# A change to a kernel

A Trainium2 kernel in Tile. Each change is traced through the code before it is run; then its result is given, and at the end why.

## The inputs

From the reference program:

~~~python
D_MODEL = 2048
BATCH = 1
SEQ = 256
DEPTH = 2
N_META = 16
BLOCK = 128
FRONT_PAD = (-N_META) % BLOCK
N_A_LAYERS = DEPTH // 2
N_B_LAYERS = DEPTH - N_A_LAYERS
RWKV_HEAD = 64
RWKV_HEADS = D_MODEL // RWKV_HEAD
LORA_DECAY = 96
LORA_ICLR = 96
LORA_VRES = 64
LORA_GATE = 256
SB_HEAD = 128
SB_HEADS = D_MODEL // SB_HEAD
D_FF = -(-8 * D_MODEL // (3 * 256)) * 256
RMS_EPS = 1e-6
GN_EPS = 64e-5
kernel_name = 'hybrid_rwkv7_stickbreaking_yoco'
_drawn_inputs = setup_inputs
def setup_inputs(seed: int = 0) -> dict:
    key = jax.random.key(seed)
    ks = iter(jax.random.split(key, 48))
    f32 = jnp.float32
    def nrm(shape, scale):
        return jax.random.normal(next(ks), shape, f32) * scale
    def unif(shape, lo, hi):
        return jax.random.uniform(next(ks), shape, f32, lo, hi)
    D, F, NA, NB = D_MODEL, D_FF, N_A_LAYERS, N_B_LAYERS
    d_in = D ** -0.5
    d_out = D ** -0.5 * (2 * DEPTH) ** -0.5
    return {
        'x': nrm((BATCH, SEQ, D), 1.0),
        'meta_tokens': nrm((N_META, D), 1.0),
        'mix_norm_g': 1.0 + nrm((DEPTH, D), 0.02),
        'ffn_norm_g': 1.0 + nrm((DEPTH, D), 0.02),
        'ffn_w_gate': nrm((DEPTH, D, F), d_in),
        'ffn_w_up': nrm((DEPTH, D, F), d_in),
        'ffn_w_down': nrm((DEPTH, F, D), F ** -0.5 * (2 * DEPTH) ** -0.5),
        'rwkv_mu': unif((NA, 6, D), 0.0, 1.0),
        'rwkv_w_r': nrm((NA, D, D), d_in),
        'rwkv_w_k': nrm((NA, D, D), d_in),
        'rwkv_w_v': nrm((NA, D, D), d_in),
        'rwkv_w_o': nrm((NA, D, D), d_out),
        'rwkv_dec_w0': unif((NA, D), -6.0, -1.0),
        'rwkv_dec_w1': nrm((NA, D, LORA_DECAY), d_in),
        'rwkv_dec_w2': nrm((NA, LORA_DECAY, D), 0.1 * LORA_DECAY ** -0.5),
        'rwkv_a_w0': nrm((NA, D), 0.1),
        'rwkv_a_w1': nrm((NA, D, LORA_ICLR), d_in),
        'rwkv_a_w2': nrm((NA, LORA_ICLR, D), 0.1 * LORA_ICLR ** -0.5),
        'rwkv_g_w1': nrm((NA, D, LORA_GATE), d_in),
        'rwkv_g_w2': nrm((NA, LORA_GATE, D), LORA_GATE ** -0.5),
        'rwkv_k_k': 0.85 + nrm((NA, D), 0.02),
        'rwkv_k_a': 1.0 + nrm((NA, D), 0.02),
        'rwkv_r_k': nrm((NA, RWKV_HEADS, RWKV_HEAD), 0.1),
        'rwkv_gn_w': 1.0 + nrm((NA, D), 0.02),
        'rwkv_gn_b': nrm((NA, D), 0.02),
        'rwkv_v_w0': 1.0 + nrm((NA - 1, D), 0.1),
        'rwkv_v_w1': nrm((NA - 1, D, LORA_VRES), d_in),
        'rwkv_v_w2': nrm((NA - 1, LORA_VRES, D), 0.1 * LORA_VRES ** -0.5),
        'kv_norm_g': 1.0 + nrm((D,), 0.02),
        'sb_w_k': nrm((D, D), d_in),
        'sb_w_v': nrm((D, D), d_in),
        'sb_k_gain': 1.0 + nrm((SB_HEAD,), 0.02),
        'sb_w_q': nrm((NB, D, D), d_in),
        'sb_q_gain': 1.0 + nrm((NB, SB_HEAD), 0.02),
        'sb_w_o': nrm((NB, D, D), d_out),
    }
def setup_inputs(seed=0):
    import zlib
    import numpy as np
    out = dict(_drawn_inputs(seed))
    spreads = {}
    factors = {'mix_norm_g': 5.106,
     'ffn_norm_g': 40.744,
     'rwkv_dec_w1': 64.0,
     'rwkv_dec_w2': 64.0,
     'rwkv_a_w0': 4.422,
     'rwkv_a_w1': 4.77,
     'rwkv_a_w2': 4.758,
     'rwkv_k_k': 200.0,
     'rwkv_k_a': 8.0,
     'rwkv_gn_w': 200.0,
     'rwkv_gn_b': 200.0,
     'kv_norm_g': 200.0,
     'sb_k_gain': 200.0,
     'sb_q_gain': 200.0,
     'rwkv_dec_w0': 3.689}
    for name, (base, spread) in spreads.items():
        noise = np.random.default_rng([zlib.crc32(name.encode()), seed]).standard_normal(out[name].shape)
        drawn = base * np.exp(spread * noise) if base else spread * noise
        out[name] = jnp.asarray(drawn.astype(out[name].dtype))
    for name, factor in factors.items():
        out[name] = (out[name] * factor).astype(out[name].dtype)
    return out
~~~

## The kernel

This version passes the check below. Parts that the changes do not touch are left out, as marked.

~~~python
# ... lines 1 to 5 stand in the diff
import concourse.tile as tile
from concourse import mybir
from concourse.bass_utils import run_bass_kernel_spmd
F32 = mybir.dt.float32
F32R = mybir.dt.float32r
AF = mybir.ActivationFunctionType
ALU = mybir.AluOpType
PSUM = bass.MemoryType.PSUM
D = 2048
NK = D // 128
META = 16
SEQ = 256
T = META + SEQ
F = 5632
NQ = 4
FB = F // 128 // NQ
HD = 64
C = 64
NCH = 4
RMS_EPS = 1e-6
GN_EPS = 64e-5
DEC_C = -math.exp(-0.5)
VEC = ["mu0", "mu1", "mu2", "mu3", "mu4", "mu5", "dec_w0", "a_w0", "k_k", "k_a", "r_k",
# ... lines 29 to 35 stand in the diff
NWX = 10
NSQ = 3
RSTEP = 4
NXL = 7
LEAD = 4
PSTEP = 8
NHEAD = 4
NTAIL = 2
NWARM = 8
KHEAD = 12
ASTRIDE = 2
ASTEP = 4
BUFS = {n: 2 for n in "ARV BK AR0 G An Tt X BV0 Tn Ys Rh S KV0 WV0 y bv hs rn".split()}
BUFS.update(bv=3, pe=6)
def _consts():
    cols = []
    pos = 0
    def put(name, a):
        nonlocal pos
        a = np.asarray(a, np.float32).reshape(128, -1)
        CONST[name] = (pos, a.shape[1])
        cols.append(a)
        pos += a.shape[1]
    p = np.arange(128)
    i64 = np.arange(64)
    blk = (p[:, None] // 64 == p[None, :] // 64).astype(np.float32)
# ... lines 62 to 71 left out
    i16 = np.arange(META)
    m0 = np.zeros((128, 2, META))
    for h in (0, 64):
        for r in (0, 32):
            m0[h + r:h + r + META, 0] = i16[:, None] < i16[None, :]
            m0[h + r:h + r + META, 1] = i16[:, None] <= i16[None, :]
# ... lines 78 to 89 left out
    reset[META::C] = 0
# ... lines 91 to 96 left out
    q = np.arange(SEQ) + META
# ... lines 98 to 112 left out
class Builder:
# ... lines 114 to 119 left out
    def dump(self, name, kt, ap):
        if name in self.dbg:
            n = ap.shape[1]
            self.nc.sync.dma_start(self.dbg[name][kt * 128:kt * 128 + ap.shape[0], :n], ap)
# ... lines 124 to 129 left out
    def vec(self, name, k):
        if name in VEC:
            i = VEC.index(name) * NK + k
            return self.vecs[:, i:i + 1]
        i = self.dvec[name] + k
        return self.dv[:, i:i + 1]
    def weights(self, src, nk, m):
        return [w for part in self.parts(src, nk, m) for w in part]
    def parts(self, src, nk, m):
        nc = self.nc
        step = max(1, 512 // m)
        for j0 in range(0, nk, 2 * step):
# ... lines 142 to 144 left out
            for k0 in range(j0, j1, step):
                k1 = min(j1, k0 + step)
                n = (k1 - k0) * m
# ... lines 148 to 151 left out
                    hi = self.whl.tile([128, n], F32R, name="whi", tag="whi")
                    lo = self.whl.tile([128, n], F32R, name="wlo", tag="wlo")
                part = raw[:, (k0 - j0) * m:(k1 - j0) * m]
                nc.scalar.copy(hi, part)
                nc.vector.tensor_tensor(lo, part, hi.bitcast(F32), ALU.subtract)
                yield [(hi[:, k * m:(k + 1) * m], lo[:, k * m:(k + 1) * m]) for k in range(k1 - k0)]
# ... lines 158 to 174 left out
    def scaled(self, dst, out, rs):
        V, n = self.nc.vector, dst.shape[1]
# ... lines 177 to 181 left out
        V.tensor_tensor(dst, out[:, :n], c, ALU.add)
        V.tensor_tensor(dst, dst, rs, ALU.mult)
    def added(self, h, out):
        n = h.shape[1]
        for c in range(0, out.shape[1], n):
            self.nc.vector.tensor_tensor(h, h, out[:, c:c + n], ALU.add)
# ... lines 188 to 190 left out
        hi = self.whl.tile([128, n], F32R, name="whi", tag="whi")
# ... lines 192 to 236 left out
    def build(self):
        tc, nc = self.tc, self.nc
        with ExitStack() as ctx:
            cp = ctx.enter_context(tc.tile_pool(name="cp", bufs=1))
            self.xs1 = ctx.enter_context(tc.tile_pool(name="xs1", bufs=NK))
            self.whl = ctx.enter_context(tc.tile_pool(name="whl", bufs=NWHL))
# ... lines 243 to 245 left out
            self.rstd_p = ctx.enter_context(tc.tile_pool(name="rstd", bufs=1))
            self.pmm = ctx.enter_context(tc.tile_pool(name="pmm", bufs=2, space=PSUM))
            self.pbank = ctx.enter_context(tc.tile_pool(name="pbank", bufs=1, space=PSUM))
# ... lines 249 to 257 left out
            with ExitStack() as c2:
# ... lines 259 to 261 left out
                self.tp = c2.enter_context(tc.tile_pool(name="tp", bufs=3))
                self.hp = c2.enter_context(tc.tile_pool(name="hp", bufs=NK))
                self.xs2 = c2.enter_context(tc.tile_pool(name="xs2b", bufs=NK))
                self.kr = c2.enter_context(tc.tile_pool(name="kr", bufs=NK))
# ... lines 266 to 275 left out
                self.ffn(1, META)
# ... lines 277 to 285 left out
    def vectors(self):
# ... lines 287 to 294 left out
        nc.vector.memset(self.dv[:, b + 4:b + 5], -math.log(2.0))
        self.lhalf = self.dv[:, b + 4:b + 5]
        self.eps = self.dv[:, b:b + 1]
        self.gneps = self.dv[:, b + 1:b + 2]
# ... lines 299 to 305 left out
        nc.vector.tensor_scalar(self.dv[:, 2 * NK:3 * NK], v16("k_a"), -1.0, 2.0,
                                ALU.mult, ALU.add)
# ... lines 308 to 310 left out
        nc.vector.tensor_scalar(self.dv[:, 3 * NK:9 * NK], self.vecs[:, 0:6 * NK], -1.0, 1.0,
                                ALU.mult, ALU.add)
# ... lines 313 to 318 left out
    def time_mix(self):
        tc, nc, a = self.tc, self.nc, self.a
        hid = self.tc.tile_pool(name="hid", bufs=1)
        self.hid_ctx = ExitStack()
# ... lines 323 to 326 left out
        self.kp = self.hid_ctx.enter_context(tc.tile_pool(name="kp", bufs=NK))
        self.dram = self.hid_ctx.enter_context(
            tc.tile_pool(name="dr", bufs=2, space=bass.MemoryType.DRAM))
        self.l2 = self.hid_ctx.enter_context(
            tc.tile_pool(name="l2", bufs=2, reuse_waits="tile"))
# ... lines 332 to 334 left out
        with ExitStack() as ctx:
            sp = ctx.enter_context(tc.tile_pool(name="sp", bufs=1, reuse_waits="tile"))
# ... lines 337 to 339 left out
            zero = sp.tile([128, 4, 2, 2, 64], F32, name="zero", tag="X", bufs=BUFS["X"])
            zero = zero.rearrange("p a b c t -> p (a b c t)")[:, :325]
            nc.gpsimd.memset(zero, 0.0)
            for i in range(2):
                st = {}
                for n, w in (("B0", 64), ("V0", 64), ("SC0", 128)):
                    st[n] = sp.tile([128, w], F32, name=f"{n}_{i}", tag=f"{n}_{i}")
# ... lines 347 to 352 left out
            self.blk = [sp.tile([128, 128], F32R, name="blk", tag=f"blk{i}") for i in range(2)]
            for t, n in zip(self.blk, ("blk", "blk64")):
                nc.scalar.copy(t, self.cst(n))
            self.P = sp.tile([128, 17 + 65 * NCH], F32, name="P", tag="P")
            nc.gpsimd.memset(self.P[:, 0:1], 1.0)
            nc.gpsimd.memset(self.P[:, 17:].rearrange("p (c t) -> p c t", t=65)[:, :, 0:1], 1.0)
            with tc.manual_schedule(engines={mybir.EngineType.PE, mybir.EngineType.SP}):
                self.scan(sp)
# ... lines 361 to 363 left out
    def prologue(self, hid):
        tc, nc, a = self.tc, self.nc, self.a
        V, A = nc.vector, nc.scalar
        with ExitStack() as ctx:
            x0 = ctx.enter_context(tc.tile_pool(name="x0", bufs=NK))
# ... lines 369 to 381 left out
            for k in range(0, NK, 2):
                sq = x0.tile([128, 2 * T], F32, name="sq", tag="hl")
                A.activation(sq, self.x2[k // 2], AF.Square)
                s2 = xtile()
                V.tensor_tensor(s2, sq[:, :T], sq[:, T:], ALU.add)
# ... lines 387 to 391 left out
            rn = self.rstd_p.tile([128, T], F32, name="rstdt", tag="rstdt")
            A.activation(r, ms, AF.Ln, bias=self.eps)
            A.activation(r, r, AF.Exp, scale=-0.5)
            V.tensor_tensor(rn, r, r, ALU.mult)
            V.scalar_tensor_tensor(rn, ms, RMS_EPS, rn, ALU.add, ALU.mult)
            V.scalar_tensor_tensor(rn, rn, -3.0, r, ALU.add, ALU.mult)
            def mixed(i, k, out):
                u = pt.tile([128, T], F32, name="u", tag="u", bufs=NSQ)
                A.mul(u, hn[k][:, :T], self.vec(f"mu{i}", k))
                V.scalar_tensor_tensor(out, hn[k][:, 1:], self.vec(f"om{i}", k), u, ALU.mult, ALU.add)
# ... lines 402 to 424 left out
            for k in range(NK):
                V.memset(hn[k][:, 0:1], 0.0)
                V.scalar_tensor_tensor(hn[k][:, 1:], xx[k], self.vec("mg0", k), rn, ALU.mult,
# ... lines 428 to 441 left out
            def key_out(m, ps):
                kt = self.kp.tile([128, T], F32, name="kt", tag="kp")
                A.copy(kt, ps)
                self.dump("k", m, kt)
                self.k.append(kt)
                s2 = xtile() if m < NK - 1 else self.rstd_p.tile([128, T], F32, name="s2",
                                                                 tag="rstdt")
                A.activation(s2, kt, AF.Square, scale=self.vec("k_k", m))
# ... lines 450 to 477 left out
            def key_norm(i, t):
                rk = hid.tile([32, T], F32, name="rk", tag="rk")
                t2 = self.rstd_p.tile([128, T], F32, name="kqr", tag="rstdt")[:32]
                A.activation(rk, t, AF.Ln)
                A.activation(rk, rk, AF.Exp, scale=-0.5)
                self.newton(rk, t, 0.0, t2)
                nc.sync.dma_start(self.rkd[16 * i:16 * i + 16], rk[:16])
# ... lines 485 to 497 left out
            def rest():
# ... lines 499 to 533 left out
                for j in range(2):
                    g = xtile()
                    A.activation(g, bk[5, j][:, :T], AF.Tanh, scale=0.5)
                    V.tensor_scalar(g, g, 0.5, 0.5, ALU.mult, ALU.add)
# ... lines 538 to 552 left out
        tick = 0
        p = 0
        while gens or p < NK:
            if p == NK and tail:
                gens.append(tail)
                tail = None
            if p < NK and tick >= p * stride:
                gens.append(make(p))
                p += 1
            for g in list(gens):
                if next(g, 0) == 0:
                    gens.remove(g)
            tick += 1
    def rstd_of(self, ms):
        nc = self.nc
        r = self.rstd_p.tile([128, T], F32, name="rstd", tag="rstd")
        n = ms.shape[1]
        t = self.rstd_p.tile([128, T], F32, name="rstdt", tag="rstdt")
        nc.scalar.activation(r[:, :n], ms, AF.Ln, bias=self.eps)
        nc.scalar.activation(r[:, :n], r[:, :n], AF.Exp, scale=-0.5)
        self.newton(r[:, :n], ms, RMS_EPS, t[:, :n])
        return r[:, :n]
    def newton(self, r, x, eps, t):
        V = self.nc.vector
        V.tensor_tensor(t, r, r, ALU.mult)
        V.scalar_tensor_tensor(t, x, eps, t, ALU.add, ALU.mult)
# ... lines 579 to 585 stand in the diff
        next(stream)
        def fill(k):
            left[0] += k
            while left[0] >= 1:
                left[0] -= 1
                next(stream, 0)
        def two(d):
            return [pairs[p] for p in (2 * d, 2 * d + 1)] if 0 <= d < NK // 2 else []
        def nth(x, i):
            return x[i] if x else None
        self.latest = None
        self.load_low(None, pairs[0])
        for d in range(-2, NK // 2):
            A, B, C, N = two(d), two(d + 1), two(d + 2), two(d + 3)
            f = fill if C else lambda k: fill(k * 7 / 8)
            self.split_low(nth(A, 0), nth(C, 0), self.latest)
            self.load_low(nth(A, 1), nth(C, 1))
            if d == -2:
                C[0].lora(4, 5)
                f(12)
                pop, head_sq, key_max, key_norm = self.late_keys
                head_sq(*pop())
                late = key_max(1)
                f(28)
                self.split_low(None, C[1], self.steps[-1])
                self.load_low(None, N[0])
                C[1].lora(0, 1)
                f(24)
                continue
            for x in A:
                x.states()
            for c in range(1, 5):
                for x in A:
                    x.step(c)
                if not B:
                    fill(1)
                elif c < 3:
                    B[c - 1].neg()
                elif c == 3:
                    if not A:
                        f(6)
                    for x in B:
                        x.chunk0()
            for x in B:
                x.scores()
            if B:
                self.diagonals(B)
            f(6 if A else 2)
            if B:
                B[0].bonus()
            for x in B:
                x.tokens()
            if A:
# ... lines 639 to 644 stand in the diff
                A[1].square()
# ... lines 646 to 670 stand in the diff
                x.left(16)
            f(5)
            if C:
                C[1].lora(0, 1)
            for x in B:
                x.right(16)
            f(5)
            for x in B:
                x.left(32)
            f(5)
            for x in B:
                x.right(32)
            if d == -1:
                key_norm(1, late)
            f(5)
            for x in B:
                x.apply()
            f(5)
            for x in B:
                x.trans()
            f(5)
        fill(100)
    def load_low(self, A, C):
        if not (A or C):
            return
        nc, a = self.nc, self.a
        self.low = self.l2.tile([128, 512], F32, name="w2", tag="w2", bufs=2)
        if C:
            p = C.p
            nc.sync.dma_start(self.low[:, :256], a["lora2"][p][:, :256])
            C.rn = C.t272("rn")
            nc.sync.dma_start(C.rn, self.rkd[2 * p:2 * p + 2].unsqueeze(1).to_broadcast([2, 64, T]))
        if A:
            nc.sync.dma_start(self.low[:, 256:], a["lora2"][A.p][:, 256:512])
    def split_low(self, A, C, after):
        c = slice(0 if C else 256, 512 if A else 256)
        h = self.l2.tile([128, 512], F32R, name="w2h", tag="w2h", bufs=1)
        l = self.l2.tile([128, 512], F32R, name="w2l", tag="w2l", bufs=1)
        hi = self.nc.scalar.copy(h[:, c], self.low[:, c])
        if after:
            nosync = mybir.DependencyInfo(mybir.DependencyClass.NoSync, mybir.DependencyReason.DATA)
            self.tc.add_manual_dep(hi.ins, after.ins.name, nosync,
                                   reason="weights that land late")
        self.nc.vector.tensor_tensor(l[:, c], self.low[:, c], h[:, c].bitcast(F32), ALU.subtract)
        for x, o, r in (C, 0, 96), (A, 256, 128):
            if x:
                x.w2 = [(h[:r, i:i + 128], l[:r, i:i + 128]) for i in (o, o + 128)]
    def bank(self, i, name):
        return self.pbank.tile([128, 512], F32, name=name, tag=f"b{i}")
    def in_step(self, op):
# ... lines 721 to 731 stand in the diff
            self.dq[i].dma_start(self.As[i * 40:i * 40 + 40], x.diag(x.s1))
    def solve(self, two):
        V, As = self.nc.vector, self.As
        Ts = self.sp.tile([80, 16, 16], F32, name="Ts", tag="Ts")
        Tm = self.sp.tile([128, 64], F32, name="Tm", tag="KV0", bufs=BUFS["KV0"])[:80]
        self.in_step(V.tensor_tensor(Ts.rearrange("p i t -> p (i t)"), As.rearrange("p i t -> p (i t)"),
                                     self.cst("eye16")[:80], ALU.add))
        for i in range(1, 15):
            n = 15 - i
# ... lines 741 to 748 stand in the diff
        for i, x in enumerate(two):
            x.Tt = x.big("Tt", 5, 64)
            s2 = self.s2[i].rearrange("(a r) i t -> r i a t", r=2)
            for r in range(2):
                self.dq[i].dma_start(x.Tt[HS[r]], s2[r, 0:64])
    def chunks(self, jobs):
        nc = self.nc
        todo = [(src, j, min(j + 8, n)) for src, n in jobs for j in range(0, n, 8)]
        raws = []
        def load():
            if len(raws) < len(todo):
                src, j0, j1 = todo[len(raws)]
                raw = self.wraw.tile([128, (j1 - j0) * 128], F32, name="raw", tag="raw")
                if isinstance(src, list):
                    for i, x in enumerate(src):
                        nc.sync.dma_start(raw[:, i * 128:i * 128 + 128], x)
                else:
                    nc.sync.dma_start(raw, src[:, j0 * 128:j1 * 128])
                raws.append(raw)
        nosync = mybir.DependencyInfo(mybir.DependencyClass.NoSync, mybir.DependencyReason.DATA)
        count = [0]
        self.steps = []
        def split(raw, k0, k1):
            hi, lo = self.whl_pair(raw[:, k0 * 128:k1 * 128])
            count[0] += 1
            if 12 < count[0] <= 30:
                self.tc.add_manual_dep(self.cast.ins, self.steps[4 * (count[0] - 4) + 3].ins.name,
                                       nosync, reason="splits in step with their use")
            return [(hi[:, k * 128:(k + 1) * 128], lo[:, k * 128:(k + 1) * 128])
                    for k in range(k1 - k0)]
# ... lines 779 to 782 left out
        for i, (src, j0, j1) in enumerate(todo):
            for k in range(0, j1 - j0, 4):
# ... lines 785 to 787 left out
                if ahead:
                    yield from ahead
                ahead = w
        yield from ahead
    def stream(self, pairs):
# ... lines 793 to 800 left out
        for p in range(NK):
            for acts, done in (self.xv, pairs[p].after_v), (self.xr, pairs[p].after_r):
                out = self.mmbank()[:, :T]
                for k in range(NK):
                    self.steps.append(self.mm3k(out, next(w), acts[k], k == 0, k == NK - 1))
# ... lines 806 to 809 left out
        steps = [(m, k) for m in range(NHEAD) for k in range(KHEAD)]
        steps += [(m, KHEAD + k) for k in range(2) for m in range(NHEAD)]
        steps += [(m, k) for m in range(NHEAD, NHEAD + NTAIL) for k in range(KHEAD + 2)]
        for m, k in steps:
# ... lines 814 to 818 left out
            self.steps.append(self.mm3k(self.wo[m], next(w), self.o[k], k == 0, False))
            yield 1
    def finish_h(self, k, n0, first, gains):
        nc = self.nc
        h = self.h[k]
        sq = self.tp.tile([128, T], F32, name="sq", tag="tmp")
        nc.scalar.activation(sq[:, n0:], h[:, n0:], AF.Square)
        if first:
            self.sqacc = self.acc.tile([128, T], F32, name="sqacc", tag="sqacc")
            nc.vector.tensor_copy(self.sqacc[:, n0:], sq[:, n0:])
        else:
            nc.vector.tensor_tensor(self.sqacc[:, n0:], self.sqacc[:, n0:], sq[:, n0:], ALU.add)
        return [self.split_gain(h[:, m0:], self.vec(g, k), pool) for g, m0, pool in gains]
# ... lines 832 to 836 left out
    def wo_first(self):
# ... lines 838 to 862 left out
        for m in range(nh + 1, NK):
            self.wo.append(self.proj(a["w_o"][m], self.o, late=m == nh + 1))
            for k in range(len(acts), min(m + 1, len(acts) + 2) if m < NK - 1 else NK):
                h = self.h[k]
                nc.vector.tensor_tensor(h, h, self.wo[k], ALU.add)
# ... lines 868 to 871 left out
    def ffn(self, layer, n0):
        nc, a = self.nc, self.a
        n = T - n0
        gains = [("g_kv", 0, self.xs1), ("g_mix1", META, self.xs2)] if layer == 0 else None
# ... lines 876 to 878 left out
        for q in range(NQ):
            acts = []
            for j in range(FB):
                if q == j == 0:
                    gp, up = self.proj_pair((a[f"w_gate{layer}"][0], a[f"w_up{layer}"][0]), hx)
                else:
                    gp = self.proj(a[f"w_gate{layer}"][q * FB + j], hx)
                t = self.tp.tile([128, T], F32, name="t", tag="tmp")
                self.scaled(t[:, :n], gp, rs)
# ... lines 888 to 909 left out
    def head_norm(self, x, n, gain, out):
        nc = self.nc
        sq = self.at.tile([128, T], F32, name="hsq", tag="hsq")
        nc.scalar.activation(sq[:, :n], x, AF.Square)
        hs = self.at.tile([128, 2 * T], F32R, name="hs", tag="hs")
        nc.scalar.copy(hs[:, :n], sq[:, :n])
        nc.vector.tensor_tensor(hs[:, T:T + n], sq[:, :n], hs[:, :n].bitcast(F32), ALU.subtract)
# ... lines 917 to 920 left out
        with self.tc.issue_after(self.pre.ins):
            nc.scalar.activation(y[:, :n], ms[:, :n], AF.Ln, bias=self.eps)
# ... lines 923 to 925 left out
        nc.vector.scalar_tensor_tensor(t[:, :n], ms[:, :n], RMS_EPS, t[:, :n], ALU.add, ALU.mult)
        nc.vector.tensor_scalar(t[:, :n], t[:, :n], -0.5, 1.5, ALU.mult, ALU.add)
        nc.vector.scalar_tensor_tensor(y[:, :n], y[:, :n], gain, t[:, :n], ALU.mult, ALU.mult)
        nc.vector.tensor_tensor(out, x, y[:, :n], ALU.mult)
    def attention(self):
        tc, nc, a = self.tc, self.nc, self.a
        rs = self.rs
        with ExitStack() as ctx:
            self.pre = tc.keep_in_program_order(
                nc.scalar.preload_act_table_set("natural_log_exp_and_others"))
            self.at = at = ctx.enter_context(tc.tile_pool(name="at", bufs=2))
# ... lines 937 to 940 left out
            def key_norm(m):
                kv = self.kr.tile([128, 2 * T], F32, name="kv", tag="hl")
                k = kv[:, :T]
                Vs.append(kv[:, T:])
# ... lines 945 to 965 left out
            for m in range(NK):
                ps = self.proj(a["sb_w_o"][m], os)
                h = self.h[m]
                self.added(h[:, META:], ps)
                self.dump("h3", m, h[:, META:])
                acts.append(self.finish_h(m, META, m == 0, [("g_ffn1", META, self.xs2)])[0])
            self.hx = acts
            self.rs = self.norm_rstd(META)
    def attn_head(self, m, K, Vv, rs, os):
        nc, a, at = self.nc, self.a, self.at
        PE, V, A = nc.tensor, nc.vector, nc.scalar
        ps = yield from self.proj_steps(a["sb_w_q"][m], self.hx3, ASTEP)
        x = at.tile([128, T], F32, name="qx", tag="kx", bufs=3)
        self.scaled(x[:, :SEQ], ps, rs[:, META:])
# ... lines 980 to 991 left out
        for c0, c1, q0, k0 in parts:
            PE.matmul(z[:, c0:c1], K[:, k0:k0 + 128], q[:, q0:], start=True, stop=True)
# ... lines 994 to 996 left out
        A.activation(e, e, AF.Exp, scale=-1.0)
        A.activation(e, e, AF.Ln, bias=self.one)
        lk = at.tile([128, n], F32, name="lk", tag="lk")
        V.scalar_tensor_tensor(lk, z[:, :n], 0.0, e, ALU.max, ALU.add)
# ... lines 1001 to 1007 left out
        two = lt[:, 112:400].rearrange("p (a t) -> p a t", a=2)[:, :, 128:144]
        PE.matmul(two, ones, lk[:, 400:416].unsqueeze(1).to_broadcast([128, 2, 16]),
                  start=False, stop=True)
        yield 1
        V.tensor_tensor(e, e, lt[:, :n], ALU.add)
# ... lines 1013 to 1024 left out
LORA = lambda nc: nc.gpsimd
HS = (slice(0, 64), slice(64, 128))
ORDER = [(c, (c + i) % 2) for i in (1, 0) for c in range(1, 5)]
class Pair:
    def __init__(self, b, p):
        self.b, self.p, self.nc = b, p, b.nc
        self.V, self.A, self.PE = b.nc.vector, b.nc.scalar, b.nc.tensor
        self.e = p % 2
    def bank(self, name, first, second):
        return self.b.bank(second if self.e else first, name)
    def t272(self, name, n=T):
        tag = ALIAS.get(name, name)
        return self.b.sp.tile([128, n], F32, name=name, tag=tag, bufs=BUFS.get(tag, 1))
    def big(self, name, *shape):
        tag = ALIAS.get(name, name)
        return self.b.sp.tile([128, *shape], F32, name=name, tag=tag, bufs=BUFS.get(tag, 1))
    def vec(self, name):
        return self.b.vec(name, self.p)
    def head_sums(self, name, block, x):
        out = self.bank(name, 4, 5)[:, :T]
# ... lines 1045 to 1047 left out
    def parts(self, x):
        hs = self.b.sp.tile([128, 2 * T], F32R, name="hs", tag="hs", bufs=BUFS["hs"])
# ... lines 1050 to 1052 left out
    def lora(self, bank0, bank1):
        b, p, V, A, nc = self.b, self.p, self.V, self.A, self.nc
        E = LORA(nc)
        kt = b.k[p]
        wd, wa = self.w2
        rn = self.rn
        zw = b.bank(bank0, "zw")
        b.mm3k(zw[:, :T], wd, b.hw, True, True)
        za = b.bank(bank1, "za")
        b.mm3k(za[:, :T], wa, b.ha, True, True)
        L = self.t272("L")
        ld = self.t272("ld")
        A.activation(ld, zw[:, :T], AF.Tanh, bias=self.vec("hdw0"), scale=0.5)
        V.tensor_scalar(ld, ld, 0.5 * DEC_C, 0.5 * DEC_C, ALU.mult, ALU.add)
        V.tensor_tensor_scan(L, b.cst("reset"), ld, 0.0, ALU.mult, ALU.add)
        ta = self.t272("ta")
        A.activation(ta, za[:, :T], AF.Tanh, bias=self.vec("ha0"), scale=0.5)
        self.P = P = b.P
        self.Pc = Pc = P[:, 17:].rearrange("p (c t) -> p c t", t=65)
        A.activation(P[:, 1:17], L[:, :META], AF.Exp)
        A.activation(Pc[:, :, 1:], L[:, META:].rearrange("p (c t) -> p c t", t=C), AF.Exp)
        self.pe = pe = self.big("pe", 4)
        A.activation(pe, L[:, META - 1:META + 3 * C:C], AF.Exp)
        Q = self.t272("Q")
        A.activation(Q, L, AF.Exp, scale=-1.0, bias=b.lhalf)
        self.k2 = k2 = self.t272("k2")
# ... lines 1079 to 1085 stand in the diff
        self.BK = BK = self.big("BK", 4, 2, 64)
        self.AR0 = AR0 = self.big("AR0", 2, META)
        st = b.static[p % 2]
        self.B0, self.V0, self.SC0 = st["B0"], st["V0"], st["SC0"]
        def c4(ap):
            return ap[:, META:].rearrange("p (q r t) -> p q r t", q=2, r=2)
# ... lines 1092 to 1101 stand in the diff
        E.tensor_tensor(par(BK, 1, 0), c4(k2), c4(Q), ALU.mult)
    def after_v(self, vp):
        A = self.A
        A.copy(self.V0[:, 32:32 + META], vp[:, :META])
        A.copy(self.ARV[:, :, 2], vp[:, META:].rearrange("p (c t) -> p c t", t=C))
    def after_r(self, rp):
        V = self.V
        V.tensor_tensor(self.AR0[:, 1], rp[:, :META], self.P[:, 1:17], ALU.mult)
        V.tensor_tensor(self.ARV[:, :, 0], rp[:, META:].rearrange("p (c t) -> p c t", t=C),
                        self.Pc[:, :, 1:], ALU.mult)
        self.rk = self.t272("rk")
        V.scalar_tensor_tensor(self.rk, rp, self.vec("hrk"), self.k2, ALU.mult, ALU.mult)
        self.rk = self.parts(self.rk)
    def chunk0(self):
        PE, cst = self.PE, self.b.cst
        z0 = self.bank("z0", 0, 1)
        for h in HS:
            PE.matmul(z0[h, 0:32], self.B0[h], self.AR0[h].rearrange("p s t -> p (s t)"),
                      start=True, stop=True)
        for h in HS:
            PE.matmul(z0[h, 64:128], self.B0[h], cst("eye64")[h], start=True, stop=True)
        for h in HS:
            PE.matmul(z0[h, 128:192], self.V0[h], cst("cen")[h, h], start=True, stop=True)
        self.V.tensor_tensor(self.SC0.rearrange("p (s x) -> p s x", s=2)[:, :, 0:META],
                             z0[:, 0:32].rearrange("p (s t) -> p s t", s=2),
                             cst("m_c0").rearrange("p (s t) -> p s t", s=2), ALU.mult)
        self.BV0 = self.big("BV0", 128)
        self.A.copy(self.BV0, z0[:, 64:192])
    def scores(self):
        b = self.b
        sb = [self.bank("ba", 2, 0), self.bank("bb", 3, 1)]
        for c, h in ORDER:
            q, r = (c - 1) // 2, (c - 1) % 2
            u = (r * 2 + q) * 128
            self.PE.matmul(sb[h][:, u:u + 128], self.BK[HS[h], c - 1].rearrange("p s t -> p (s t)"),
                           self.ARV[HS[h], c - 1, 0:2].rearrange("p s t -> p (s t)"),
# ... lines 1138 to 1149 left out
        self.nc.gpsimd.tensor_copy(self.Rh, self.ARV[:, :, 0])
# ... lines 1151 to 1154 left out
    def neg(self):
        b = self.b
        b0 = [self.bank("b00", 0, 2), self.bank("b01", 1, 3)]
        for c, h in ORDER:
            q, r = (c - 1) // 2, (c - 1) % 2
            self.PE.matmul(b0[h][HS[r], q * 64:(q + 1) * 64], self.ARV[HS[h], c - 1, 1],
# ... lines 1161 to 1164 left out
    def bonus(self):
        bp = self.head_sums("bonus", self.b.blk[0], self.rk)
        self.bv = self.t272("bv")
        self.V.tensor_tensor(self.bv[:, :META], self.V0[:, 32:32 + META], bp[:, :META], ALU.mult)
        c4 = lambda x: x[:, META:].rearrange("p (c t) -> p c t", t=C)
        self.V.tensor_tensor(c4(self.bv), self.ARV[:, :, 2], c4(bp), ALU.mult)
    def tokens(self):
        b, PE, A = self.b, self.PE, self.A
        tb = self.bank("tb", 2, 0)
        for r in range(2):
            for q in range(2):
                u = (r * 2 + q) * 128
                PE.transpose(tb[:, u:u + 128], self.BK[:, q * 2 + r].rearrange("p s t -> p (s t)"),
                             b.cst("ident"))
        tv = self.bank("tv", 3, 1)
        for r in range(2):
            for q in range(2):
                u = (r * 2 + q) * 128
                c = q * 2 + r
                PE.matmul(tv[HS[r], u:u + 128], self.ARV[:, c, 1], b.cst("ident"), start=True, stop=True)
                PE.matmul(tv[HS[1 - r], u:u + 128], self.ARV[:, c, 2], b.cst("cen"), start=True, stop=True)
        for r in range(2):
            A.copy(self.G[:, r, :, 0].rearrange("p (h q) t -> p h q t", h=2),
                   tb[:, r * 256:r * 256 + 256].rearrange("p (q h t) -> p h q t", q=2, h=2))
        self.X = X = self.big("X", 4, 2, 2, 64)
# ... lines 1190 to 1197 stand in the diff
                PE.matmul(kv[HS[r], (h * 2 + q) * 64:(h * 2 + q + 1) * 64],
                          self.G[HS[1 - r], r, h * 2 + q, 2], X[HS[1 - r], r * 2 + q, 0, h],
                          start=True, stop=True)
        for h in HS:
            PE.matmul(k0[h, 0:64], self.SC0[h, 0:64], self.BV0[h, 64:128], start=True, stop=True)
        for r in range(2):
            A.copy(X[HS[r], r * 2:r * 2 + 2, 1],
                   kv[HS[r], 0:256].rearrange("p (h q t) -> p q h t", q=2, h=2))
        self.KV0 = self.big("KV0", 64)
        A.copy(self.KV0, k0[:, 0:64])
    def left(self, s):
        b, V, PE = self.b, self.V, self.PE
        Tt, An = self.Tt, self.An
        flat = "p c t -> p (c t)"
        self.Tn = self.big("Tn", 4, 64)
        op = V.transpose(self.Tn.rearrange(flat), Tt[:, :4].rearrange(flat))
        if s == 16:
            b.in_step(op)
        yb = self.bank("yb", 2, 3)
        for i in range(4):
            for r in HS:
                PE.matmul(yb[r, i * 64:i * 64 + 64], An[r, i], Tt[r, i], start=True, stop=True)
        if s == 32:
            for h in HS:
                PE.matmul(yb[h, 256:320], Tt[h, 4], self.KV0[h], start=True, stop=True)
        self.Ys = self.big("Ys", 4, 64)
        V.tensor_tensor(self.Ys, yb[:, :256].rearrange("p (c t) -> p c t", t=64),
                        b.cst(f"lv{s}").unsqueeze(1).to_broadcast([128, 4, 64]), ALU.mult)
        if s == 32:
            self.WV0 = self.big("WV0", 64)
            V.tensor_tensor(self.WV0, yb[:, 256:320], self.BV0[:, 64:128], ALU.add)
    def right(self, s):
        zb = self.bank("zb", 4, 5)
        for i in range(4):
            for r in HS:
                self.PE.matmul(zb[r, i * 64:i * 64 + 64], self.Tn[r, i], self.Ys[r, i], start=True, stop=True)
# ... lines 1234 to 1236 left out
        self.V.tensor_tensor(self.Tt[:, :4], self.Tt[:, :4],
                             zb[:, :256].rearrange("p (c t) -> p c t", t=64), ALU.add)
# ... lines 1239 to 1241 left out
    def apply(self):
        b, X = self.b, self.X
        wa = self.bank("wa", 2, 3)
# ... lines 1245 to 1251 left out
        self.Ah = self.big("Ah", 4, 64)
        self.V.tensor_copy(self.Ah, wa.rearrange("p (a s t) -> p a s t", a=4, s=2)[:, :, 0])
        for r in range(2):
            b.latest = self.A.copy(X[HS[r], r * 2:r * 2 + 2, 0], wa4[HS[r], :, :, 1])
    def trans(self):
        b, V = self.b, self.V
        self.Mp = self.big("Mp", 4, 64)
        rm = [self.bank("rm0", 4, 2), self.bank("rm1", 5, 3)]
        for c, h in [(1, 0), (2, 1), (3, 0), (4, 1), (1, 1), (2, 0), (3, 1), (4, 0)]:
            q, r = (c - 1) // 2, (c - 1) % 2
            self.PE.matmul(rm[r][HS[h], q * 128:q * 128 + 128], self.Ah[HS[r], h * 2 + q],
                           self.G[HS[r], r, h * 2 + q, 0:2], start=True, stop=True)
        for r in range(2):
            x = rm[r][:, :256].rearrange("p (q s t) -> p q s t", q=2, s=2)
            V.tensor_tensor(self.Mp.rearrange("p (q r) t -> p q r t", q=2)[:, :, r], x[:, :, 0],
                            b.cst("eye64").unsqueeze(1).to_broadcast([128, 2, 64]), ALU.add)
            rh = self.Rh.rearrange("p (q r) t -> p q r t", q=2)[:, :, r]
            V.tensor_tensor(rh, x[:, :, 1], rh, ALU.add)
    def half(self, kind, c, i):
        o = META + (c - 1) * C if kind == "y" else T + (c - 1) * 64
        return self.cb[HS[i], o:o + 64]
    def states(self):
        PE = self.PE
        self.cb = cb = self.bank("cb", 4, 5)
        for h in HS:
            PE.matmul(cb[h, 0:META], self.WV0[h], self.SC0[h, 64:64 + META], start=True, stop=True)
        for c in range(1, 5):
            q, r = (c - 1) // 2, (c - 1) % 2
            for kind in "sy" if c < 4 else "y":
                for i in range(2):
                    x, g = self.X[:, r * 2 + q, 0, i], self.G[:, r, i * 2 + q]
                    w = (g[:, 0], x) if kind == "s" else (x, g[:, 1])
                    PE.matmul(self.half(kind, c, i), *w, start=False, stop=False, skip_group_check=True)
    def step(self, c):
        A, S = self.A, self.S
        for kind in "sy" if c < 4 else "y":
            for i, h in enumerate(HS):
                w = (self.Mp[h, c - 1], S[h, c - 1]) if kind == "s" else (S[h, c - 1], self.Rh[h, c - 1])
                self.PE.matmul(self.half(kind, c, i), *w, start=False, stop=True, skip_group_check=True)
        if c < 4:
            A.activation(S[:, c], self.cb[:, T + (c - 1) * 64:T + c * 64], AF.Copy,
                         scale=self.pe[:, c:c + 1])
            return
        self.y = self.t272("y")
        A.copy(self.y, self.cb[:, :T])
        self.b.dump("y", self.p, self.y)
    def square(self):
        sq = self.t272("sq")
        self.A.activation(sq, self.y, AF.Square)
# ... lines 1301 to 1311 stand in the diff
        V.scalar_tensor_tensor(sq, vb, GN_EPS, sq, ALU.add, ALU.mult)
        V.scalar_tensor_tensor(rs2, sq, -3.0, rs2, ALU.add, ALU.mult)
        V.tensor_tensor(y, y, rs2, ALU.mult)
        V.scalar_tensor_tensor(y, y, self.vec("mgn"), self.bv, ALU.mult, ALU.add)
# ... lines 1316 to 1322 stand in the diff
        self.V.scalar_tensor_tensor(o, self.y, self.vec("gn_b"), gp[:, :T], ALU.add, ALU.mult)
        b.dump("o", self.p, o)
        b.oraw.append(o)
def blocks(w, m=128):
    k, n = w.shape
    return np.ascontiguousarray(w.reshape(k // 128, 128, n // m, m).transpose(2, 1, 0, 3)
                                ).reshape(n // m, 128, (k // 128) * m)
def prepare(i):
    f = lambda n: np.asarray(i[n], np.float32)
    xt = np.concatenate([f("meta_tokens"), f("x")[0]], 0).T
    out = {"xT": np.ascontiguousarray(xt.reshape(NK, 128, T).transpose(1, 0, 2))}
    out["consts"] = CONST_ARR
    mu = f("rwkv_mu")[0]
    vs = {f"mu{j}": mu[j] for j in range(6)}
    vs.update(dec_w0=f("rwkv_dec_w0")[0], a_w0=f("rwkv_a_w0")[0], k_k=f("rwkv_k_k")[0],
              k_a=f("rwkv_k_a")[0], r_k=f("rwkv_r_k")[0].reshape(-1), gn_w=f("rwkv_gn_w")[0],
              gn_b=f("rwkv_gn_b")[0], g_mix0=f("mix_norm_g")[0], g_ffn0=f("ffn_norm_g")[0],
              g_kv=f("kv_norm_g"), g_mix1=f("mix_norm_g")[1], g_ffn1=f("ffn_norm_g")[1])
    cols = [vs[n].reshape(NK, 128).T for n in VEC]
    cols += [f("sb_k_gain").reshape(128, 1), f("sb_q_gain")[0].reshape(128, 1)]
    out["vecs"] = np.ascontiguousarray(np.concatenate(cols, 1))
    for n, s in (("w_r", "rwkv_w_r"), ("w_k", "rwkv_w_k"), ("w_v", "rwkv_w_v"), ("w_o", "rwkv_w_o"),
                 ("sb_w_q", "sb_w_q"), ("sb_w_o", "sb_w_o")):
        out[n] = blocks(f(s)[0])
    for n in ("sb_w_k", "sb_w_v"):
        out[n] = blocks(f(n))
# ... lines 1349 to 1372 left out
~~~

## The check

Each version is built for the chip and then run in the instruction-level simulator with its race detector on. The run must end, and the outputs must be finite and agree with the reference within bounds. A version can fail by a data race, a semaphore race, a deadlock, NaN or inf, wrong values, a read of memory that it has not written, or a refusal by the build. The simulator fills memory that was never written with NaN and refuses most reads of bytes that still belong to an earlier tile. Tile gives a tile its slot at its first write; tiles of one tag take their slots in the order in which the code first writes them, while other ready work may be reordered; a deadlock over slots is found when the kernel is built.

## Change 1, to the kernel above

~~~diff
--- before.py
+++ after.py
@@ -1,5 +1,5 @@
 import math
-from contextlib import ExitStack
+from contextlib import ExitStack, nullcontext
 import numpy as np
 import concourse.bacc as bacc
 import concourse.bass as bass
@@ -29,7 +29,7 @@
        "gn_w", "gn_b", "g_mix0", "g_ffn0", "g_kv", "g_mix1", "g_ffn1"]
 NV = len(VEC) * NK + 2
 CONST = {}
-ALIAS = {"kk": "ld", "rs20": "L", "rs21": "Q", "rk": "Q", "Ah": "Tn", "Mp": "Ys", "sq": "ta"}
+ALIAS = {"kk": "ld", "rs2": "L", "rk": "Q", "Ah": "Tn", "Mp": "Ys", "sq": "ta"}
 NRAW = 4
 NWHL = 6
 G0 = 4
@@ -579,7 +579,7 @@
         V.tensor_scalar(t, t, -0.5, 1.5, ALU.mult, ALU.add)
         V.tensor_tensor(r, r, t, ALU.mult)
     def scan(self, sp):
-        self.sp = sp
+        self.sp, tc = sp, self.tc
         pairs = {p: Pair(self, p) for p in range(NK)}
         stream = self.stream(pairs)
         left = [0]
@@ -639,6 +639,8 @@
                 A[0].square()
                 A[0].variance()
             f(2)
+            if A:
+                A[0].norm()
             if B:
                 B[1].bonus()
             if A:
@@ -646,25 +648,26 @@
             f(2)
             if A:
                 A[1].variance()
-                self.norms(A)
-            if C:
-                C[0].lora(2, 3)
             f(2)
-            if B:
-                self.solve(B)
-            f(4)
-            if A:
-                A[0].gate()
-            if A or C:
-                self.split_low(nth(A, 1), nth(C, 1), self.steps[-1])
-                self.load_low(nth(B, 0), nth(N, 0))
-            f(2)
-            for x in B:
-                x.values()
-            f(6)
-            if A:
-                A[1].gate()
-            f(10 if A else 8)
+            with tc.issue_after(self.solve(B).ins) if B else nullcontext():
+                if A:
+                    A[1].norm()
+                if C:
+                    C[0].lora(2, 3)
+                f(4)
+                if A or C:
+                    self.split_low(nth(A, 1), nth(C, 1), self.steps[-1])
+                    self.load_low(nth(B, 0), nth(N, 0))
+                f(4)
+                for x in B:
+                    x.values()
+                f(4)
+                if A:
+                    A[0].gate()
+                f(4)
+                if A:
+                    A[1].gate()
+                f(6 if A else 4)
             if B:
                 self.inverse(B)
             for x in B:
@@ -721,11 +724,6 @@
         nosync = mybir.DependencyInfo(mybir.DependencyClass.NoSync, mybir.DependencyReason.DATA)
         self.tc.add_manual_dep(op.ins, self.steps[-1].ins.name, nosync,
                                reason="operands that land late")
-    def norms(self, two):
-        for x in two:
-            x.log()
-        for x in two:
-            x.norm()
     def diagonals(self, two):
         self.As = self.sp.tile([80, 16, 16], F32, name="As", tag="As")
         for i, x in enumerate(two):
@@ -741,8 +739,9 @@
             t = Tm[:, :i * n].rearrange("p (i t) -> p i t", t=n)
             V.tensor_tensor(t, Ts[:, 0:i, i:i + 1].to_broadcast([80, i, n]),
                             As[:, i:i + 1, i + 1:].to_broadcast([80, i, n]), ALU.mult)
-            V.tensor_tensor(Ts[:, 0:i, i + 1:], Ts[:, 0:i, i + 1:], t, ALU.add)
+            op = V.tensor_tensor(Ts[:, 0:i, i + 1:], Ts[:, 0:i, i + 1:], t, ALU.add)
         self.Ts = Ts
+        return op
     def inverse(self, two):
         for i, x in enumerate(two):
             self.dq[i].dma_start(x.diag(self.s2[i]), self.Ts[i * 40:i * 40 + 40])
@@ -1079,7 +1078,8 @@
         E.tensor_scalar(k2, ta, self.vec("k_a"), self.vec("oka"), ALU.mult, ALU.add)
         E.tensor_tensor(k2, k2, kt, ALU.mult)
         kk = self.t272("kk")
-        V.scalar_tensor_tensor(kk, kt, self.vec("k_k"), rn, ALU.mult, ALU.mult)
+        E.tensor_scalar(kk, kt, self.vec("k_k"), -1.0, ALU.mult, ALU.mult)
+        E.tensor_tensor(kk, kk, rn, ALU.mult)
         b.dump("kk", p, kk)
         b.dump("k2", p, k2)
         self.ARV = ARV = self.big("ARV", 4, 3, 64)
@@ -1092,10 +1092,11 @@
         def par(tile, first, second):
             f = tile.rearrange("p (q r) s t -> p q (r s) t", q=2)
             return f[:, :, first:second + 3:2 + second - first]
-        V.scalar_tensor_tensor(AR0[:, 0], kk[:, :META], -1.0, P[:, :META], ALU.mult, ALU.mult)
-        V.scalar_tensor_tensor(ARV[:, :, 1], kk[:, META:].rearrange("p (c t) -> p c t", t=C), -1.0,
-                               Pc[:, :, :C], ALU.mult, ALU.mult)
-        V.scalar_tensor_tensor(kk, ta, 1.0, kk, ALU.add, ALU.mult)
+        E.tensor_tensor(AR0[:, 0], kk[:, :META], P[:, :META], ALU.mult)
+        E.tensor_tensor(ARV[:, :, 1], kk[:, META:].rearrange("p (c t) -> p c t", t=C), Pc[:, :, :C],
+                        ALU.mult)
+        E.tensor_scalar(ta, ta, -1.0, -1.0, ALU.mult, ALU.add)
+        E.tensor_tensor(kk, ta, kk, ALU.mult)
         E.tensor_tensor(self.B0[:, 0:META], kk[:, :META], Q[:, :META], ALU.mult)
         E.tensor_tensor(par(BK, 0, 1), c4(kk), c4(Q), ALU.mult)
         E.tensor_tensor(self.B0[:, 32:32 + META], k2[:, :META], Q[:, :META], ALU.mult)
@@ -1190,8 +1191,8 @@
         A.copy(X[:, :, 0], tv.rearrange("p (c h t) -> p c h t", c=4, h=2))
     def values(self):
         b, PE, A, X = self.b, self.PE, self.A, self.X
-        kv = self.bank("kv", 2, 4)
-        k0 = self.bank("k0", 3, 5)
+        kv = self.bank("kv", 2, 0)
+        k0 = self.bank("k0", 3, 1)
         for h in range(2):
             for c in range(1, 5):
                 q, r = (c - 1) // 2, (c - 1) % 2
@@ -1301,11 +1302,10 @@
         self.squares = self.parts(sq)
     def variance(self):
         self.vb = self.head_sums("vb", self.b.blk[1], self.squares)
-    def log(self):
-        self.rs2 = self.t272(f"rs2{self.e}")
-        self.A.activation(self.rs2, self.vb, AF.Ln, bias=self.b.gneps)
     def norm(self):
-        V, A, y, vb, rs2 = self.V, self.A, self.y, self.vb, self.rs2
+        V, A, y, vb = self.V, self.A, self.y, self.vb
+        rs2 = self.t272("rs2")
+        A.activation(rs2, vb, AF.Ln, bias=self.b.gneps)
         A.activation(rs2, rs2, AF.Exp, scale=-0.5)
         sq = self.t272("sq")
         V.tensor_tensor(sq, rs2, rs2, ALU.mult)
@@ -1316,7 +1316,7 @@
     def gate(self):
         b = self.b
         w = self.w2
-        gp = self.bank("gp", *((0, 1) if self.p < NK - 2 else (4, 5)))
+        gp = self.bank("gp", 4, 5)
         b.mm3k(gp[:, :T], w[0], b.hg[0], True, False)
         b.mm3k(gp[:, :T], w[1], b.hg[1], False, True)
         o = b.kp.tile([128, T], F32, name="o", tag="kp")
~~~

### Trace

1. Hunks in diff order.
   - Import of `nullcontext`.
   - `ALIAS`: `rs20`→`L` and `rs21`→`Q` become one `rs2`→`L` (one slot).
   - `scan`: binds `tc`.
   - `scan` loop: `A[0].norm()` moves before `B[1].bonus()`. `solve(B)` moves ahead of `A[1].norm()` and `C[0].lora(2, 3)`. The rest sits inside `issue_after`. The mid `split_low`/`load_low` (tags `w2`, `w2h`, `w2l`) now precede `A[0].gate()`, and fills are redistributed.
   - `norms` removed.
   - `solve` returns its last op.
   - `lora`: `kk`, `AR0`, `ARV` products and `1+ta` move from V to gpsimd, with signs changed.
   - `values`: banks (2,0)/(3,1) instead of (2,4)/(3,5).
   - `norm` absorbs `log`.
   - `gate`: always banks 4/5.

2. The context expression. `with tc.issue_after(self.solve(B).ins) if B else nullcontext():` parses as one conditional expression. `op` is set in `for i in range(1, 15)`, last at i=14, and `in_step` already uses `.ins` on such a result. At d=7 B is empty and `nullcontext` serves. Closed.

3. Fill counts against the stream. Two groups of 16 steps make 32 per pair, 64 per iteration.
   - Middle trip with A: 6+2+2+2, then 4+4+4+4+6=22, then six `f(5)`=30, giving 64.
   - d=-1: 6+2+2+2+2, then 4+4+4+4+4=20, then 30, giving 64.
   - d=-2: 12+28+24=64.

   `C[0].lora` now stands after 12 fills. With the initial `next(stream)` the position is at most about 13, while `after_v` follows the 16th matmul group, so `self.ARV` exists by then. `after_r` comes at 32, before `C[1].lora` at about 12+22+10=44, so the single `k2`, `Q` and `P` buffers are read before being rewritten.

   Last trips: the output steps want `o[12]` from step 48. At d=6 the second gate comes near 28·7/8, about 25. Lines 814 to 818 are left out, but the printed order suffices.

4. Does one `L` slot for both `rs2` tiles fail? Order of first writes: previous `C[1].lora` L, A0's rs2, A1's rs2, `C[0].lora` L. Each is local to its method: `norm` no longer stores `self.rs2`, and L's last readers are the exps in the same `lora`. Tag `ta` (`sq`) likewise runs A0.square, A0.norm, A1.square, A1.norm, C0's `ta`, each consumed before the next is written. Closed.

5. `bv` has 3 slots. At `B[1].bonus` the live tiles are A0, A1, B0, and the fourth needs A0's. The old code wrote the fourth before tracing `A[0].norm`; now the last reader, `V.scalar_tensor_tensor(y, y, ..., self.bv, ...)`, is traced first. The new order is easier.

6. `w2h` has one slot: can the mid split block `A[0].gate` for ever? The top split gives A[0] views of tile h1, read by `b.mm3k(gp[:, :T], w[0], ...)`. The mid `split_low` asks for h2 before that gate is traced, so `nc.scalar.copy(h[:, c], ...)` must wait for the gate's matmuls.
   - PE is in program order. Between split and gate it holds stream matmuls and `values`. The streams need `whl` tiles, and `values` needs G, X, SC0 and BV0. None read h2.
   - The PE readers of h2 are `C[1].lora` and `A[1].gate`, both after `A[0].gate`.
   - SP is in order too. `load_low(B[0], N[0])` takes a `w2` slot (2): its third tile waits for the first, read by the top split only. N[0]'s `rn` waits for C[0]'s, read in `lora` on gpsimd. Neither waits for h2.
   - ACT and V are not in the manual set `{PE, SP}`, so the h2 copy and subtract can stand aside while other ready work goes on.

   The chain is gate → release → copy → later readers, with no way back. No cycle, and h1 is not overwritten since the slot is held.

7. Does `issue_after` close a cycle? It orders V instructions of the block, weight subtracts and `after_r` included, behind the last op of `solve`. `solve` needs `As`, filled by DMA from the scores, and `steps[-1]`, a matmul traced before the block. That matmul's low weights were also split before the block. PE's earlier `A[1].variance` needs A0.norm's V work for the `ta` slot, and this is outside the block. Every edge points backwards.

   `Tm` uses a `KV0` slot of two. B1's KV0 copy on ACT waits for `solve`, which waits for nothing later. Closed.

8. PSUM banks, one tile per tag.
   - Even pair: bonus 4, variance 4, gate 4, then `zb` 4. Odd pair: the same on 5. vb's readers are in `norm`, traced before the gate.
   - `values` B0: banks 2/3 after tokens and after `C[0].lora(2, 3)`, whose `zw`/`za` are read by ACT tanh.
   - B1: banks 0/1 after its `tb`/`tv`, freed by the copies in `tokens`. `C[1].lora(0, 1)` then waits for the kv/k0 copies.

   Bank sharing between engines is ordered through the tile dependencies. The Trainium skill's PSUM page asks for bank-level guarding, and tag reuse supplies it.

9. Gpsimd operands. `kt`, `rn`, `P`, `ta`, `kk`, `AR0`, `ARV` are all SBUF tiles, so the PSUM prohibition in the Trainium skill's PSUM page is not met. `tensor_scalar` with a `[128,1]` operand is already used for `k2`. Views match: `[128,16]`, and `[128,4,64]` against `Pc[:, :, :C]`.

   The GPSIMD page warns that program order does not fence the Q7 cores. Here every op reads the partitions it writes, and Tile adds waits besides.

10. Signs. kk = -kt·k_k·rn; AR0 = kk·P equals the old -kk·P. ta becomes -(1+ta), and the product with -kk is (1+ta)·kk. `k2` reads `ta` before it is altered. In the printed lines no later reader wants the old `ta`; `k2` is already made. Values agree to rounding.

11. Weighing. No new name is read before it is written, SBUF tags do not grow, and sums and signs agree. The riskiest new access is the mid `w2h` write traced ahead of `A[0].gate`. It closes because on PE only `A[1].gate` and `C[1].lora`, both later, need the new tile, and ACT and V may be reordered. The forecast is a pass, with some remaining risk of a slot deadlock there.

Verdict before the run: it passes the check (chance of passing: 79 in 100).

### Result

The version passed the check. It also gave the right result on a Trainium2 chip.

## Why change 1 passed

A near version deadlocked:

~~~text
DeadlockException: Deadlock detected!
Tile bv_3473 (needed by I-3474, InstTensorTensor from kernel.py::1172) is waiting for a slot of tag 'bv' (without tag= or offset=, a tile's tag is its name) of pool 'sp' (bufs=3); all of that tag's slots are held by bv_2582, bv_2636, bv_3417.
Tile rn_3613 (needed by I-3614, InstDMACopy from kernel.py::703) is waiting for a slot of tag 'rn' (without tag= or offset=, a tile's tag is its name) of pool 'sp' (bufs=2); all of that tag's slots are held by rn_2751, rn_3221.
Tile vb_3493 (needed by I-3494, InstMatmult from kernel.py::1048) is waiting for a slot of tag 'b5' of pool 'pbank' (bufs=1); all of that tag's slots are held by bonus_3470.
[cut]
~~~

From that version to this one:

~~~diff
--- before.py
+++ after.py
@@ -30,5 +30,5 @@
 NV = len(VEC) * NK + 2
 CONST = {}
-ALIAS = {"kk": "ld", "rs20": "L", "rs21": "Q", "rk": "Q", "Ah": "Tn", "Mp": "Ys", "sq": "ta"}
+ALIAS = {"kk": "ld", "rs2": "L", "rk": "Q", "Ah": "Tn", "Mp": "Ys", "sq": "ta"}
 NRAW = 4
 NWHL = 6
@@ -640,4 +640,6 @@
                 A[0].variance()
             f(2)
+            if A:
+                A[0].norm()
             if B:
                 B[1].bonus()
@@ -650,5 +652,5 @@
             with tc.issue_after(self.solve(B).ins) if B else nullcontext():
                 if A:
-                    self.norms(A)
+                    A[1].norm()
                 if C:
                     C[0].lora(2, 3)
@@ -723,9 +725,4 @@
         self.tc.add_manual_dep(op.ins, self.steps[-1].ins.name, nosync,
                                reason="operands that land late")
-    def norms(self, two):
-        for x in two:
-            x.log()
-        for x in two:
-            x.norm()
     def diagonals(self, two):
         self.As = self.sp.tile([80, 16, 16], F32, name="As", tag="As")
@@ -1306,9 +1303,8 @@
     def variance(self):
         self.vb = self.head_sums("vb", self.b.blk[1], self.squares)
-    def log(self):
-        self.rs2 = self.t272(f"rs2{self.e}")
-        self.A.activation(self.rs2, self.vb, AF.Ln, bias=self.b.gneps)
     def norm(self):
-        V, A, y, vb, rs2 = self.V, self.A, self.y, self.vb, self.rs2
+        V, A, y, vb = self.V, self.A, self.y, self.vb
+        rs2 = self.t272("rs2")
+        A.activation(rs2, vb, AF.Ln, bias=self.b.gneps)
         A.activation(rs2, rs2, AF.Exp, scale=-0.5)
         sq = self.t272("sq")
~~~

The weak point is the V chain of `A[0].norm()` against `issue_after(self.solve(B).ins)`. The code's rules decide it: `bv=3`, one slot per bank tag, PE in program order, and the language rule that `issue_after` adds an edge from each instruction traced in its block on that engine.

The near version traced `self.norms(A)` inside the block. Its message gives two links: bv_3473 finds three holders, and vb_3493 waits for `b5`, held by bonus_3470. Tiles of one tag are first written in code order, and `b5` is the bank of an odd pair's bonus, so the waiting tile is B1's and the bv holders are A0, A1 and B0. The loop then reads:
- `B[1].bonus()` needs A0's `bv`, released only by `self.bv, ALU.mult, ALU.add)` in `norm`.
- That V op is behind the last op of `solve`.
- `in_step` ties `solve` to `self.steps[-1]`, a matmul after `A[1].variance()` on PE.
- That variance needs `b5`, which the bonus keeps until the stalled `bv` writes read it.

The passing version puts `A[0].norm()` before `B[1].bonus()`, outside the block, so its V ops have no edge to `solve` and a `bv` slot comes free. `A[1].norm()` may stay inside: no fifth `bv` is asked for before `solve`. The kernel before the change had no such edge. The version also gave the right result on a chip.

The trace in hindsight. Steps 5 and 7 decided it: step 5 saw `bv` with 3 slots and A0's last reader traced first; step 7 placed A0.norm "outside the block". They were never joined into the loop `bv` → `issue_after` → `steps[-1]` → `b5`, and step 11 ranked `w2h` as the riskiest access instead.

Step 3 is false in two places. One is the sum "`C[1].lora` at about 12+22+10=44". Only one `f(5)`, after `x.left(16)`, stands before it, so 12+22+5=39. It still lies after 32, and before the next value step at 48, so the conclusion holds. The other is that `C[0].lora` stands after 12 fills, at a position of at most about 13: at d=-1 the fills before it are 6+2+2+2+2=14, so the position is about 15, which is still short of the 16th group.

Step 3 also leaned on left-out lines for the output steps, and step 7 on them for when the low weights are split. The pass settles the `w2h` slot doubt.

To carry over. When a block is put under `issue_after`, check each instruction in it on the anchor's engine that frees a slot: if something traced before the anchor needs that slot and meanwhile holds up an in-order engine that the anchor waits for, the edge closes a deadlock.
